# A change to a kernel

A Trainium2 kernel in Tile. Each change is traced through the code before it is run; then its result is given, and at the end why.

## The inputs

From the reference program:

~~~python
D_MODEL = 1024
BATCH = 1
SEQ = 256
DEPTH = 2
CHUNK = 64
N_A_LAYERS = DEPTH // 2
N_B_LAYERS = DEPTH - N_A_LAYERS
A_HEADS = 8
A_HEAD_K = 128
A_HEAD_V = 128
A_QK_WIDTH = A_HEADS * A_HEAD_K
A_V_WIDTH = A_HEADS * A_HEAD_V
A_CONV = 4
A_CONV_WIDTH = 2 * A_QK_WIDTH + A_V_WIDTH
A_IN_WIDTH = 2 * A_QK_WIDTH + 2 * A_V_WIDTH + 2 * A_HEADS
B_HEADS = 16
B_HEAD_DIM = 64
B_WIDTH = B_HEADS * B_HEAD_DIM
LEFT_CHUNKS = 8
BAND = (LEFT_CHUNKS + 1) * CHUNK
REL_CLIP = 256
FFN_DIM = 2816
FFN_CONV = 3
EPS = 1e-6
NEG_INF = -1e30
DEPTH_2 = 1
CTX_LEN = 256
GRID_W = 64
RET_HEADS = 4
RET_DK = 128
RET_DV = 128
RET_CHUNK = 128
RET_W = RET_HEADS * RET_DV
RET_SCALE = RET_DK ** -0.5
ATT_HEADS = 8
ATT_KV_HEADS = 2
ATT_GROUP = ATT_HEADS // ATT_KV_HEADS
ATT_HD = 64
ATT_W = ATT_HEADS * ATT_HD
ATT_SCALE = ATT_HD ** -0.5
Q_BLOCK = 128
MIX_W = RET_W + ATT_W
D_FF = 4 * D_MODEL
ROPE_BASE = 10000.0
RQ_OFF = 0
RK_OFF = RQ_OFF + RET_HEADS * RET_DK
RG_OFF = RV_OFF + RET_W
def setup_inputs(seed=0):
    out = dict(first_inputs(seed))
    for name, value in second_inputs(seed + 1).items():
        if name != "x":
            out[name + "_2"] = value
    return out
def setup_inputs(seed=0):
    import zlib
    import numpy as np
    out = dict(_drawn_inputs(seed))
    spreads = {}
    factors = {'a_out_norm': 4.377,
     'kv_norm': 8.0,
     'b_norm': 8.0,
     'b_rel_bias': 4.945,
     'f_norm': 2.922,
     'f_conv_b': 5.925,
     'final_norm': 2.784,
     'norm1_g_2': 8.0,
     'norm2_g_2': 8.0,
     'ret_gn_g_2': 8.0,
     'q_norm_g_2': 8.0,
     'k_norm_g_2': 8.0,
     'final_norm_g_2': 2.738}
    for name, (base, spread) in spreads.items():
        noise = np.random.default_rng([zlib.crc32(name.encode()), seed]).standard_normal(out[name].shape)
        drawn = base * np.exp(spread * noise) if base else spread * noise
        out[name] = jnp.asarray(drawn.astype(out[name].dtype))
    for name, factor in factors.items():
        out[name] = (out[name] * factor).astype(out[name].dtype)
    return out
~~~

## The kernel

This version passes the check below. Parts that the changes do not touch are left out, as marked.

~~~python
from contextlib import ExitStack, contextmanager
import numpy as np
import concourse.bass as bass
import concourse.tile as tile
from concourse import bacc, mybir
from concourse._compat import with_exitstack
from concourse.bass_utils import run_bass_kernel_spmd
F32 = mybir.dt.float32
F32R = mybir.dt.float32r
AF = mybir.ActivationFunctionType
ALU = mybir.AluOpType
AX = mybir.AxisListType
PSUM = bass.MemoryType.PSUM
S = 256
D = 1024
KD = 8
FF = 2816
KF = 22
FF2 = 4096
EPS = 1e-6
NVW = 1
XGN = (4, 3, 4)
PARTS = 4
KROLE = "rp:a,kp:z,kk:p,kq:p,vp:a"
# ... lines 25 to 31 stand in the diff
_off = 0
for _n, _w in [("gains", 72), ("a_conv", 96), ("a_on", 1), ("A_log", 8), ("ba_bias", 1), ("ba_sgn", 1),
               ("f_conv0", 132), ("f_conv1", 132), ("f_b0", 44), ("f_b1", 44), ("b_mod", 48),
               ("gn", 4), ("qg", 64), ("kg", 64), ("rate", 8)]:
    COLS[_n] = (_off, _w)
    _off += _w
NPAR = _off
NPAR0 = COLS["f_conv0"][0]
CMAT = ["tri", "suf", "maskM", "maskA", "lo16"]
def const_mats():
# ... lines 42 to 49 left out
    return np.ascontiguousarray(np.concatenate([m[n] for n in CMAT], axis=1))
def rope_consts():
# ... lines 52 to 58 left out
    aa = np.concatenate([row[:, None] * af, col[:, None] * af], axis=-1)
# ... lines 60 to 63 left out
    tab = np.concatenate(out, axis=-1)
    return np.ascontiguousarray(tab.reshape(2, 128, 384).transpose(1, 0, 2))
# ... lines 66 to 75 left out
def prep(x, a_norm, a_w_in, a_conv, a_A_log, a_dt_bias, a_out_norm, a_w_out, kv_norm, w_kv, b_norm,
# ... lines 77 to 91 left out
    parts = [col(a_norm[0]), col(f_norm[0]), col(f_norm[1]), col(kv_norm), col(b_norm[0]),
# ... lines 93 to 96 left out
    d["par"] = np.ascontiguousarray(np.concatenate(parts, axis=1))
    d["cm"] = const_mats()
    d["ident"] = np.eye(128, dtype=np.float32)
    d["rope"] = rope_consts()
# ... lines 101 to 104 left out
    d["w_a"] = units(np.concatenate([w[:, 1024:2048], w[:, 0:1024], w[:, 2048:4096]], axis=1), 256)
    d["w_ba"] = units(w[:, 4096:4112], 16)[0]
    d["w_ao"] = units(a_w_out[0], 256)
    for l in range(2):
        u = f_w_up[l].reshape(D, 2, KF, 128).transpose(0, 2, 1, 3).reshape(D, 2 * FF)
# ... lines 110 to 127 left out
    d["w_mod"] = np.ascontiguousarray(w_mod_2[0].T).reshape(48, 128, D)
# ... lines 129 to 131 left out
    aq = w[:, 2048:2560].reshape(D, 2, 4, 64).transpose(0, 2, 1, 3).reshape(D, 512)
    d["w_in2"] = units(np.concatenate([w[:, :2048], aq, w[:, 2560:]], axis=1), 256)
    wo = w_out_2[0]
    ao = wo[512:].reshape(2, 4, 64, D).transpose(1, 0, 2, 3).reshape(512, D)
    d["w_o2"] = units(np.concatenate([wo[:512], ao], axis=0), 256)
# ... lines 137 to 141 left out
def tile_kernel(ctx: ExitStack, tc: tile.TileContext, I: dict, out: bass.AP):
    nc = tc.nc
    V, A, T, G = nc.vector, nc.scalar, nc.tensor, nc.gpsimd
    tables = {AF.Silu: "silu_and_others", AF.Exp: "natural_log_exp_and_others",
# ... lines 146 to 150 left out
    def act(out, in_, func, **kw):
        def chain(i):
            if state["last"] is not None:
                tc.add_manual_dep(i.ins, state["last"].name, mybir.DependencyInfo(
                    mybir.DependencyClass.NoSync, mybir.DependencyReason.DATA), reason="table sets")
            state["last"] = i.ins
        name = tables.get(func)
        if name and name != state["set"]:
            chain(A.preload_act_table_set(name))
            state["set"] = name
        i = A.activation(out, in_, func, **kw)
        if name:
            chain(i)
        return i
    cst = ctx.enter_context(tc.tile_pool(name="cst", bufs=1))
    rawp = ctx.enter_context(tc.tile_pool(name="rawp", bufs=3))
    hip = ctx.enter_context(tc.tile_pool(name="hip", bufs=3))
    lop = ctx.enter_context(tc.tile_pool(name="lop", bufs=3))
    hp = ctx.enter_context(tc.tile_pool(name="hp", bufs=1))
    tp = ctx.enter_context(tc.tile_pool(name="tp", bufs=2))
    cur = {}
    pspool = ctx.enter_context(tc.tile_pool(name="ps", bufs=1, space=PSUM))
    used = {b: b for b in range(8)}
    def bank(role):
        b = min(cur["banks"][role], key=used.get)
        used[b] = max(used.values()) + 1
        return f"b{b}"
    def roles(**num):
        free = sorted(used, key=used.get)
        cur["banks"], cur["roles"] = {}, {}
        for role, (n, names) in num.items():
            cur["banks"][role], free = free[:n], free[n:]
            cur["roles"].update({name: role for name in names})
    def axp(shape, name="ax"):
        return pspool.tile(shape, F32, name=name, tag=bank(cur["roles"][name]))
    def mmp(name="mm"):
        return axp([128, 2, S], name)
# ... lines 188 to 191 left out
    def pc(name, i=0, n=1):
        o = COLS[name][0] + i
        return par0[:, o:o + n] if o < NPAR0 else par[:, o - NPAR0:o - NPAR0 + n]
# ... lines 195 to 198 left out
    G.memset(ones, 1.0)
    epst = cst.tile([128, 1], F32, name="epst", tag="epst")
    G.memset(epst, EPS)
    modp = ctx.enter_context(tc.tile_pool(name="modp", bufs=1))
    mod = modp.tile([128, 48], F32, name="mod", tag="mod")
    modc = modp.tile([128, 16], F32, name="modc", tag="modc")
    ident = modp.tile([128, 128], F32, name="ident", tag="ident")
    def bc_mid(ap, n):
        return ap.unsqueeze(1).to_broadcast([ap.shape[0], n, ap.shape[1]])
    def wload(src, kt, c, parts=1, before=None, dve=False, site=None):
        pool = min(POOLS.get(site, 0), kt)
        raw = rawp.tile([128, kt, c], F32, name="raw", tag="raw")
        hi = hip.tile([128, kt, c], F32R, name="whi", tag="whi")
        lo = lop.tile([128, kt, c], F32R, name="wlo", tag="wlo")
        for i in range(parts):
            ks = slice(i * kt // parts, (i + 1) * kt // parts)
            if before:
                before(i)
            nc.sync.dma_start(out=raw[:, ks], in_=src.rearrange("p (k c) -> p k c", k=kt)[:, ks])
            (V.tensor_copy if dve else A.copy)(hi[:, ks], raw[:, ks])
            cut = (i + 1) * kt // parts - (pool // parts)
            for E, a, b in ((V, i * kt // parts, cut), (G, cut, (i + 1) * kt // parts)):
                if a < b:
                    cur["lo"] = E.tensor_tensor(out=lo[:, a:b], in0=raw[:, a:b], in1=hi[:, a:b], op=ALU.subtract)
        return hi, lo
    def mm3(ps, lh, ll, rh, rl, first, last):
        T.matmul(ps, lh, rh, start=first, stop=False)
        T.matmul(ps, lh, rl, start=False, stop=False)
        T.matmul(ps, ll, rh, start=False, stop=last)
    def proj_T(w, x, kt=KD, c=256):
        (wh, wl), (xh, xl) = w, x
        ps = mmp()
        for j in range(c // 128):
            for k in range(kt):
                cs = slice(j * 128, j * 128 + 128)
# ... lines 234 to 236 left out
    def steps_T(w, x, ps, c=256):
        (wh, wl), (xh, xl) = w, x
        for j in range(c // 128):
            for k in range(KD):
                cs = slice(j * 128, j * 128 + 128)
                mm3(ps[:, j, :], wh[:, k, cs], wl[:, k, cs], xh[:, k, :], xl[:, k, :],
                    k == 0, k == KD - 1)
                if j + 1 < c // 128 or k + 1 < KD:
                    yield
    def steps_N(w, x, ps):
        (wh, wl), (xh, xl) = w, x
        for t in range(2):
            ts = slice(t * 128, t * 128 + 128)
            for k in range(KD):
                T.matmul(ps[:, t, :], xh[:, k, ts], wh[:, k, :], start=k == 0, stop=False)
                T.matmul(ps[:, t, :], xh[:, k, ts], wl[:, k, :], start=False, stop=False)
                T.matmul(ps[:, t, :], xl[:, k, ts], wh[:, k, :], start=False, stop=k == KD - 1)
                if not t or k + 1 < KD:
                    yield
    def proj_first(w, x, n=S):
        (wh, wl), (xh, xl) = w, x
        pj = [mmp().rearrange("p a b -> p (a b)")[:, 0:n] for _ in range(2)]
        for k in range(KD):
            for j in range(2):
                cs = slice(j * 128, j * 128 + 128)
                mm3(pj[j], wh[:, k, cs], wl[:, k, cs], xh[:, k, :], xl[:, k, :], k == 0, k == KD - 1)
        return pj
    def proj_N(w, x):
        (wh, wl), (xh, xl) = w, x
        ps = mmp()
        for t in range(2):
            ts = slice(t * 128, t * 128 + 128)
            for k in range(KD):
                T.matmul(ps[:, t, :], xh[:, k, ts], wh[:, k, :], start=k == 0, stop=False)
                T.matmul(ps[:, t, :], xh[:, k, ts], wl[:, k, :], start=False, stop=False)
                T.matmul(ps[:, t, :], xl[:, k, ts], wh[:, k, :], start=False, stop=k == KD - 1)
        return ps
    def sumsq_add(acc, src, first, scale=None):
        n = src.shape[1]
        dst = acc if first else tp.tile([128, 2, S], F32, name="sq", tag="sq")[:, 0:n]
        if scale is None:
            act(dst, src, AF.Square)
# ... lines 279 to 283 left out
    def rstd_of(ps, n, shape, tag="rstd", bufs=1, pool=None, late=False):
        y = tp.tile(shape, F32, name="ry", tag="ry" + tag, bufs=bufs)
        act(y, ps, AF.Ln, bias=epst, scale=1.0 / n)
        act(y, y, AF.Exp, scale=-0.5)
# ... lines 288 to 295 left out
        V.scalar_tensor_tensor(out=t, in0=ps, scalar=n * EPS, in1=t, op0=ALU.add, op1=ALU.mult)
        V.tensor_scalar(out=t, in0=t, scalar1=-0.5 / n, scalar2=1.5, op0=ALU.mult, op1=ALU.add)
        V.tensor_tensor(out=t, in0=t, in1=y, op=ALU.mult)
        return t
    def fold(acc):
        V.tensor_tensor(out=acc[:, 0, :], in0=acc[:, 0, :], in1=acc[:, 1, :], op=ALU.add)
    def sumsq_last(acc, src, j, scale=None):
# ... lines 303 to 306 left out
        ps = axp([128, S], name)
# ... lines 308 to 355 left out
            (G if p < POOLS.get("X" + gname, 0) else V).tensor_tensor(out=xl[:, 2 * p:2 * p + 2, :], in0=xn, in1=xh[:, 2 * p:2 * p + 2, :],
                            op=ALU.subtract)
        return xh, xl
    def residual(h, u, ps, gate, js=(0, 1)):
# ... lines 360 to 376 left out
    def out_start(wname, x):
        w = wload(I[wname][0], KD, 256, site=f"{wname}0")
        pj = [mmp(), mmp()]
        seen = []
        def feed(*ks):
            for k in ks:
                seen.append(k)
                for j in range(2):
                    cs = slice(j * 128, j * 128 + 128)
                    mm3(pj[j][:, j, :], w[0][:, k, cs], w[1][:, k, cs], x[0][:, k, :], x[1][:, k, :],
                        len(seen) == 1, len(seen) == KD)
            return pj
        return feed
# ... lines 390 to 408 left out
    def delta(h):
# ... lines 410 to 413 left out
        with tc.tile_pool(name="dr", bufs=1, space=bass.MemoryType.DRAM) as dr, \
                tc.tile_pool(name="ph0", bufs=1) as ph, tc.tile_pool(name="ph0b", bufs=2) as pb:
# ... lines 416 to 446 left out
            sm = [128, 2, 16]
# ... lines 448 to 521 left out
            Xa = ph.tile([64, 16, 64], F32, name="X", tag="X")
# ... lines 523 to 560 left out
            def tokens(u):
# ... lines 562 to 566 left out
                for j in range(2):
                    for c in range(2):
                        hd = 2 * u + j
# ... lines 570 to 575 left out
                for j in range(2):
                    hd = 2 * u + j
# ... lines 578 to 585 left out
            def system(hg, c):
# ... lines 587 to 591 left out
                for hh in range(4):
                    hd = hg * 4 + hh
# ... lines 594 to 600 left out
                tri_ = ph.tile([128, 16, 16], F32, name="T", tag="bar")
# ... lines 602 to 647 left out
            def upper16():
                pp = axp(blk, "pp")
# ... lines 650 to 666 left out
            def upper32():
                pp = axp(blk, "pp")
# ... lines 669 to 680 left out
            def upper64(c):
                pp = axp([64, 8, 64], "pp")
# ... lines 683 to 685 left out
            def value(u):
# ... lines 687 to 694 left out
                for j in range(2):
                    for c in range(2):
                        hd = 2 * u + j
# ... lines 698 to 700 left out
            def chain(name, f, hg, dst, eng=A.copy):
                ps = axp(kv4, name)
                for hh in range(4):
                    ops = f(hh, 4 * hg + hh)
# ... lines 705 to 760 left out
    def conv_ffn(h, acc, xg, l, nxt, also, also_up, done=None):
        roles(mm=(7, ("mm",)), a=(1, ("ax",)))
        with tc.tile_pool(name=f"pf{l}", bufs=1) as ph, tc.tile_pool(name=f"pf{l}b", bufs=2) as pb:
# ... lines 764 to 768 left out
            for c in range(KF):
# ... lines 770 to 774 left out
                for j in range(2):
                    ch = j * KF + c
                    act(y[:, j, :], ps[:, j, :], AF.Identity, scale=pc(f"f_conv{l}", 88 + ch),
                                 bias=pc(f"f_b{l}", ch))
# ... lines 779 to 782 left out
                sg = pb.tile([128, S], F32, name="fsg", tag="fsg")
# ... lines 784 to 791 left out
    def down(wname, kt, x, h, gate=None, nxt=None, also=None, done=None):
        if not done:
            xg = xg_tiles() if nxt is not None else None
            acc = tp.tile([128, 2, S], F32, name="acc", tag="acc", bufs=1)
        xh, xl = x
        for u in range(4):
            pj = [mmp(), mmp()] if u in (0, 3) else [mmp()] * 2
            for i in range(4):
                j, b = (i // 2, i % 2) if u else (i % 2, i // 2)
                wh, wl = wload(I[wname][2 * (2 * u + j) + b], kt, 128, site=f"{wname}{4 * u + i}")
# ... lines 802 to 814 left out
    def chunk_attention(h, acc, xg):
        roles(mm=(3, ("mm",)), s=(2, ("sp",)), p=(2, ("pp",)), o=(1, ("op", "ax")))
        with tc.tile_pool(name="pa", bufs=1) as ph, tc.tile_pool(name="pab", bufs=2) as pb:
            ps0 = proj_first(wload(I["w_k"][0], KD, 256, site="k0"), xg)
            rstd = rstd_fin(acc)
            rcol = ph.tile([128, 2], F32, name="rcol", tag="rcol")
            rps = axp([128, 2])
# ... lines 822 to 828 left out
            vt = ph.tile([128, 2, D], F32, name="vt", tag="vt")
            oh = ph.tile([128, KD, S], F32R, name="oh", tag="oh")
            ol = ph.tile([128, KD, S], F32R, name="ol", tag="ol")
            for j in range(2):
                V.tensor_tensor(out=kT[:, j, :], in0=ps0[j], in1=rstd, op=ALU.mult)
            def key(u):
                ps = mmp()
                yield from steps_T(wload(I["w_k"][u], KD, 256, site=f"k{u}"), xg, ps)
                for j in range(2):
                    V.tensor_tensor(out=kT[:, 2 * u + j, :], in0=ps[:, j, :], in1=rstd, op=ALU.mult)
                yield
            def query(u):
                ps = mmp()
                yield from steps_T(wload(I["w_q"][u], KD, 256, site=f"q{u}"), xq, ps)
                A.copy(qT[:, 2 * u:2 * u + 2, :], ps)
                yield
            def value(u):
                ps = mmp()
                yield from steps_N(wload(I["w_v"][u], KD, 256, site=f"v{u}"), xg, ps)
                for t in range(2):
                    act(vt[:, t, 256 * u:256 * u + 256], ps[:, t, :], AF.Identity, scale=rcol[:, t:t + 1])
                yield
            def products():
                for step in L1UNITS.split()[1:]:
                    yield from {"K": key, "Q": query, "V": value}[step[0]](int(step[1]))
            stream = products()
            def fill(n):
                for _ in range(n):
                    next(stream, None)
            es = [slice(0, 64), slice(64, 128)]
            prob = {}
            def scores(cn):
                rb = pb.tile([128, 2, 384], F32, name="rb", tag="rb")
                nc.sync.dma_start(out=rb, in_=I["rb"][:, 2 * cn:2 * cn + 2, :])
                sps = [axp([128, 384], "sp") for _ in range(2)]
                for q, n in ((0, 128), (128, 256)):
                    for e, pr in enumerate(es):
                        T.matmul(sps[e][:, q:q + n], qT[pr, cn, q:q + 128], kT[pr, cn, 0:n],
                                 start=True, stop=True)
                prob[cn] = []
                for e in range(2):
                    s = pb.tile([128, 384], F32, name="s", tag="s", bufs=4)
                    V.scalar_tensor_tensor(out=s, in0=sps[e], scalar=0.125, in1=rb[:, e, :],
                                           op0=ALU.mult, op1=ALU.add)
                    mx = pb.tile([128, 2], F32, name="mx", tag="mx", bufs=4)
                    sm = pb.tile([128, 2], F32, name="sm", tag="sm", bufs=4)
                    for i, c in enumerate((slice(0, 128), slice(128, 384))):
                        V.tensor_reduce(out=mx[:, i:i + 1], in_=s[:, c], axis=AX.X, op=ALU.max, negate=True)
                        act(s[:, c], s[:, c], AF.Exp, bias=mx[:, i:i + 1], accum_out=sm[:, i:i + 1])
                    V.reciprocal(sm, sm)
                    for i, c in enumerate((slice(0, 128), slice(128, 384))):
                        V.tensor_scalar(out=s[:, c], in0=s[:, c], scalar1=sm[:, i:i + 1], scalar2=None,
                                        op0=ALU.mult)
                    prob[cn].append(s)
            pts = {}
            def transposed(cn):
                pts[cn] = []
                for e in range(2):
                    pp = axp([128, 384], "pp")
                    for j in range(3):
                        T.transpose(pp[:, 128 * j:128 * j + 128], prob[cn][e][:, 128 * j:128 * j + 128], ident)
                    pt = pb.tile([128, 384], F32, name="pt", tag=f"pt{e}")
                    A.copy(pt, pp)
                    pts[cn].append(pt)
            def weighted(cn):
                op = axp([128, S], "op")
                for q, t, c, first, last in ((0, 0, 0, True, True), (128, 0, 128, True, False),
                                             (128, 1, 256, False, True)):
                    for e, pr in enumerate(es):
                        vc = slice(cn * 128 + 64 * e, cn * 128 + 64 * e + 64)
                        T.matmul(op[pr, q:q + 128], vt[:, t, vc], pts[cn][e][:, c:c + 128],
                                 start=first, stop=last)
                A.copy(oh[:, cn, :], op)
                V.tensor_tensor(out=ol[:, cn, :], in0=op, in1=oh[:, cn, :], op=ALU.subtract)
            with tc.manual_schedule(engines={mybir.EngineType.PE}):
                fill(70)
                feed = None
                for n in range(8):
                    scores(n)
                    if n == 7:
                        feed = out_start("w_bo", (oh, ol))
                        feed(0, 1, 2, 3, 4)
                    else:
                        fill(5)
                    if n:
                        transposed(n - 1)
                        feed(5) if feed else fill(4)
                        weighted(n - 1)
                    else:
                        fill(4)
                    if n < 7:
                        fill(7)
                transposed(7)
                feed(6)
                weighted(7)
                first = feed(7)
            return out_residual("w_bo", (oh, ol), h, nxt=gain("f_norm1", 0, 8), first=first)
    def modulation(pool, cb, order):
        raws = []
        def load(j):
            raw = pool.tile([128, D], F32, name="mraw", tag="mraw", bufs=3)
            i = nc.sync.dma_start(out=raw, in_=I["w_mod"][j])
            if cur["lo"] is not None:
                after(i, cur["lo"])
            raws.append(raw)
        for j in order[:2]:
            load(j)
        for n, j in enumerate(order):
            lo = cur["lo"]
            if j < 16:
                junk = tp.tile([128, D], mybir.dt.bfloat16, name="junk", tag="sq")
                after(V.scalar_tensor_tensor(out=junk, in0=raws[n], scalar=1.0, in1=cb["cc"], op0=ALU.mult,
                                             op1=ALU.mult, accum_out=modc[:, j:j + 1]), lo)
            after(V.scalar_tensor_tensor(out=raws[n], in0=raws[n], scalar=1.0, in1=cb["c"], op0=ALU.mult,
                                         op1=ALU.mult, accum_out=mod[:, j:j + 1]), lo)
            if n + 2 < len(order):
                load(order[n + 2])
            yield
    def bg(n):
        for _ in range(n):
            next(cur["bg"], None)
    def mod_gain(pool, gname, m, i):
        gm = pool.tile([128, 8], F32, name="gm", tag="gm" + gname + str(i))
        V.scalar_tensor_tensor(out=gm, in0=m[:, 8 * i:8 * i + 8], scalar=1.0, in1=gain(gname, 0, 8),
                               op0=ALU.add, op1=ALU.mult)
        return gm
    cx = {}
    def context_split(ph):
        cT = ph.tile([128, KD, S], F32, name="cT", tag="xh")
        nc.sync.dma_start(out=cT, in_=I["ctxT"])
        V.tensor_tensor(out=modc, in0=modc, in1=pc("b_mod", 0, 16), op=ALU.add)
# ... lines 960 to 963 left out
        cx["x"] = split_mod(xg_tiles(), cT, rstd_fin(acc), mod_gain(ph, "norm1", modc, 1), modc)
    def context(ph):
        cx["kT"] = ph.tile([128, 4, S], F32, name="ckT", tag="ckT")
        cx["v"] = ph.tile([128, 2, 512], F32, name="cv", tag="ckv")
        cx["kall"] = ph.tile([128, 512], F32, name="kall", tag="kall")
        cx["vall"] = ph.tile([128, 4, 128], F32, name="vall", tag="vall")
    def tok_transpose(dst, src, n, name="tt"):
        ps = axp([128, n, S], name)
        for j in range(n):
            for t in range(2):
                T.transpose(ps[:, j, t * 128:t * 128 + 128], src[:, t, j * 128:j * 128 + 128], ident)
        A.copy(dst, ps)
    def head_rstd(pool, ps, n, tag):
# ... lines 977 to 979 left out
        V.tensor_reduce(out=ss, in_=sq.rearrange("p t (n d) -> p t n d", d=64), axis=AX.X, op=ALU.add)
        return rstd_of(ss, 64, [128, 2, n], "h" + tag)
    def rope(pool, ps, cos, sin, n, d, r=None):
        hf = d // 2
        x = ps.rearrange("p t (n d) -> p t n d", d=d)
        shp = [128, 2, n, d]
        if r is not None:
            xr = tp.tile(shp, F32, name="xr", tag="xn")
            V.tensor_tensor(out=xr, in0=x, in1=r.unsqueeze(3).to_broadcast(shp), op=ALU.mult)
            x = xr
        o = pool.tile([128, 2, n * d], F32, name="rot", tag="rot", bufs=2)
        o4 = o.rearrange("p t (n d) -> p t n d", d=d)
        V.tensor_tensor(out=o4, in0=x, in1=cos.unsqueeze(2).to_broadcast(shp), op=ALU.mult)
        b = tp.tile(shp, F32, name="rb", tag="sq")
        hs = [128, 2, n, hf]
        V.tensor_tensor(out=b[:, :, :, 0:hf], in0=x[:, :, :, hf:d],
                        in1=sin[:, :, 0:hf].unsqueeze(2).to_broadcast(hs), op=ALU.mult)
        V.tensor_tensor(out=b[:, :, :, hf:d], in0=x[:, :, :, 0:hf],
                        in1=sin[:, :, hf:d].unsqueeze(2).to_broadcast(hs), op=ALU.mult)
        V.tensor_tensor(out=o4, in0=o4, in1=b, op=ALU.add)
        return o
    def second(h, accs, mx):
        with tc.tile_pool(name="pt", bufs=1) as ph, tc.tile_pool(name="ptb", bufs=2) as pb:
            roles(mm=(2, ("mm",)), t=(1, ("tt", "ax")), s=(2, ("sp", "rs")), p=(2, ("pp", "ro", "rt")),
                  o=(1, ("op",)))
            rp = ph.tile([128, 2, 384], F32, name="rope", tag="rope")
            nc.sync.dma_start(out=rp, in_=I["rope"])
            rcos, rsin, acos, asin = (rp[:, :, 0:128], rp[:, :, 128:256], rp[:, :, 256:320],
# ... lines 1008 to 1013 left out
            r2 = rstd_of(ms, D, [128, S], pool=ph)
# ... lines 1015 to 1017 left out
            x2 = [mx.tile([128, KD, S + 2], F32R, name=n, tag=n) for n in ("x2h", "x2l")]
# ... lines 1019 to 1022 left out
            for u in range(2):
                ps = proj_N(wload(I["w_in2"][2 + u], KD, 256, site=f"c{2 + u}"), cx["x"])
                k = pb.tile([128, 2, 256], F32, name="ck", tag="rot")
                A.copy(k, ps)
                tok_transpose(cx["kT"][:, 2 * u:2 * u + 2, :], k, 2)
            for u in range(2):
                ps = proj_N(wload(I["w_in2"][4 + u], KD, 256, site=f"c{4 + u}"), cx["x"])
                A.copy(cx["v"][:, :, 256 * u:256 * u + 256], ps)
            ps = proj_N(wload(I["w_in2"][10], KD, 256, site="c10"), cx["x"])
            A.copy(cx["vall"][:, 0:2, :], ps[:, :, 128:256])
            r = head_rstd(ph, ps[:, :, 0:128], 2, "k")
            kc = pb.tile([128, 2, 2, 64], F32, name="kc", tag="rot")
            V.tensor_tensor(out=kc, in0=ps[:, :, 0:128].rearrange("p t (n d) -> p t n d", d=64),
                            in1=r.unsqueeze(3).to_broadcast([128, 2, 2, 64]), op=ALU.mult)
            kg4 = pc("kg", 0, 64).unsqueeze(1).to_broadcast([128, 4, 64])
            V.tensor_tensor(out=kc.rearrange("p t n d -> p (t n) d"),
                            in0=kc.rearrange("p t n d -> p (t n) d"), in1=kg4, op=ALU.mult)
# ... lines 1040 to 1051 stand in the diff
            y = ph.tile([128, 8], F32, name="lgy", tag="lgy")
            u1 = ph.tile([128, 8], F32, name="lgu", tag="lgu")
            act(y, pc("rate", 0, 8), AF.Exp)
            V.tensor_scalar(out=u1, in0=y, scalar1=-1.0, scalar2=1.0, op0=ALU.mult, op1=ALU.add)
            V.scalar_tensor_tensor(out=y, in0=u1, scalar=-1.0, in1=y, op0=ALU.add, op1=ALU.add)
            act(lg, u1, AF.Ln)
            V.reciprocal(u1, u1)
            V.tensor_tensor(out=y, in0=y, in1=u1, op=ALU.mult)
            V.tensor_tensor(out=lg, in0=lg, in1=y, op=ALU.subtract)
            lns = ph.tile([128, 1], F32, name="lns", tag="lns")
            G.memset(lns, float(np.log(128.0 ** -0.5)))
            nlg = ph.tile([128, 8], F32, name="nlg", tag="nlg")
            V.tensor_scalar(out=nlg, in0=lg, scalar1=-1.0, scalar2=None, op0=ALU.mult)
            lgc = ph.tile([128, 8], F32, name="lgc", tag="lgc")
            V.tensor_scalar(out=lgc, in0=lg, scalar1=256.0, scalar2=float(np.log(128.0 ** -0.5)),
                            op0=ALU.mult, op1=ALU.add)
            rqT = ph.tile([128, 4, S], F32, name="rqT", tag="rqT")
            rkT = ph.tile([128, 4, S], F32, name="rkT", tag="rkT")
            rv = ph.tile([128, 2, 512], F32, name="rv", tag="rv")
            sg = ph.tile([128, 2, 512], F32, name="sg", tag="sg")
            aqT = ph.tile([128, 4, S], F32, name="aqT", tag="aqT")
# ... lines 1073 to 1100 stand in the diff
                gl = pb.tile(c2, F32, name="gl", tag="gl")
                gx = pb.tile(c2, F32, name="gx", tag="gx")
                gt = tp.tile(c2, F32, name="gt", tag="xn")
                act(gt, ds[:, 1], AF.Identity, scale=gb)
                V.scalar_tensor_tensor(out=gl, in0=ds[:, 0], scalar=gf, in1=gt, op0=ALU.mult, op1=ALU.add)
                act(gl, gl, AF.Exp, bias=lns)
                for j in range(2):
                    dj = gl[:, j, 128 * j:128 * j + 128]
                    V.scalar_tensor_tensor(out=dj, in0=ident, scalar=128.0 ** -0.5, in1=dj,
                                           op0=ALU.mult, op1=ALU.add)
                gt = tp.tile(c2, F32, name="gt", tag="xn")
                act(gx, ds[:, 2], AF.Exp, scale=gf, bias=lgc[:, hd:hd + 1])
# ... lines 1113 to 1119 stand in the diff
                    rs = axp(c2, "rs")
                    for j in range(2):
# ... lines 1122 to 1127 stand in the diff
                    for j in range(4):
                        vv = cx["v"][:, j, vc] if j < 2 else rv[:, j - 2, vc]
                        T.matmul(ro[:, t, :], sT[:, j, 128 * t:128 * t + 128], vv,
                                 start=j == 0, stop=j == 3)
                mu = pb.tile([128, 2], F32, name="mu", tag="mu")
                V.tensor_reduce(out=mu, in_=ro, axis=AX.X, op=ALU.add)
                V.tensor_scalar(out=mu, in0=mu, scalar1=-1.0 / 128, scalar2=None, op0=ALU.mult)
                oc = pb.tile([128, 2, 128], F32, name="oc", tag="oc")
                os_ = tp.tile([128, 2, 128], F32, name="os", tag="sq")
                va = pb.tile([128, 2], F32, name="va", tag="va")
                for t in range(2):
                    act(oc[:, t, :], ro[:, t, :], AF.Identity, bias=mu[:, t:t + 1])
                    act(os_[:, t, :], oc[:, t, :], AF.Square, accum_out=va[:, t:t + 1])
                r = rstd_of(va, 128, [128, 2], "g", bufs=2)
# ... lines 1142 to 1195 stand in the diff
            V.tensor_tensor(out=x2[1][:, :, S:S + 2], in0=sh, in1=x2[0][:, :, S:S + 2], op=ALU.subtract)
            h, acc, _ = out_residual("w_o2", (oh, ol), h, mod[:, 16:24], gm2, [t[:, :, 0:S] for t in x2], first)
            return h, acc, x2, gm2
    def mlp(h, acc, xg, gm2):
        roles(mm=(7, ("mm",)), a=(1, ("ax",)))
        with tc.tile_pool(name="pm", bufs=1) as ph:
            pj = proj_first(wload(I["w_f1"][0], KD, 256, site="f10"), xg, S + 2)
            rstd = rstd_fin(acc)
# ... lines 1204 to 1206 left out
            for u in range(16):
                us = slice(2 * u, 2 * u + 2)
                r = tp.tile([128, 2, S], F32, name="rl", tag="sq")
                if u < XGN[2]:
                    if u:
                        pj = proj_first(wload(I["w_f1"][u], KD, 256, site=f"f1{u}"), xg, S + 2)
                    for j in range(2):
                        b = ph.tile([128, 1], F32, name="shb", tag="shb", bufs=2)
                        V.tensor_copy(b, pj[j][:, S:S + 1])
                        V.tensor_tensor(out=r[:, j, :], in0=pj[j][:, 0:S], in1=rstd, op=ALU.mult)
                        act(r[:, j, :], r[:, j, :], AF.Relu, bias=b)
                else:
                    act(r, proj_T(wload(I["w_f1"][u], KD, 256, site=f"f1{u}"), x), AF.Relu)
                act(r, r, AF.Square)
                A.copy(hh_[:, us, :], r)
                V.tensor_tensor(out=hl_[:, us, :], in0=r, in1=hh_[:, us, :], op=ALU.subtract)
            def done(k0, n):
                ks = slice(k0, k0 + n)
# ... lines 1225 to 1230 left out
                for k in range(k0, k0 + n):
                    act(h[:, k, :], h[:, k, :], AF.Identity, scale=gain("final2", k))
            acc = tp.tile([128, 2, S], F32, name="acc", tag="acc", bufs=1)
            down("w_f2", 16, (hh_, hl_), h, mod[:, 40:48], done=done)
            ss = axp([128, S])
            for i in range(2):
                T.matmul(ss, ones, acc[:, i, :], start=i == 0, stop=i == 1)
            rstd = rstd_of(ss, D, [128, S], late=True)
            for p in range(4):
                us = slice(2 * p, 2 * p + 2)
                (G if p == 1 else V).tensor_tensor(out=h[:, us, :], in0=h[:, us, :], in1=bc_mid(rstd, 2), op=ALU.mult)
                nc.sync.dma_start(out=out[:, us, :], in_=h[:, us, :])
    h, acc, xg = delta(h)
    with tc.tile_pool(name="macc", bufs=1) as mp:
        cb = {}
        for n in ("c", "cc"):
            cb[n] = mp.tile([128, D], F32, name=n + "b", tag=n + "b")
            nc.sync.dma_start(out=cb[n], in_=I[n + "b"])
            act(cb[n], cb[n], AF.Silu)
        cur["bg"] = modulation(mp, cb, [*range(16, 32), *range(0, 9), *range(32, 44), *range(9, 16), *range(44, 48)])
# ... lines 1251 to 1253 left out
        nx = ctx.enter_context(tc.tile_pool(name="nx", bufs=1, side="right"))
        accs = [p.tile([128, 2, S], F32, name="acc", tag="acc", bufs=1) for p in (tp, nx)]
# ... lines 1256 to 1259 left out
                    sumsq_add(a, hs, k0 == 0, g)
                else:
                    sumsq_last(a, hs, k0 % 2, g)
        conv_ffn(h, acc, xg, 1, None,
                             lambda ph, i: context_split(ph) if i == 9 else bg(i < 7 or i > 11),
                             lambda i: bg(4 < i < 17), done)
        V.tensor_tensor(out=mod, in0=mod, in1=pc("b_mod", 0, 48), op=ALU.add)
    with tc.tile_pool(name="mx", bufs=1) as mx:
# ... lines 1268 to 1274 stand in the diff
    with tile.TileContext(nc) as tc:
        tile_kernel(tc, I, o)
    return nc
def kernel(**inputs):
    d = prep(**{k: np.asarray(v) for k, v in inputs.items()})
    nc = build(d, (128, KD, S))
    r = run_bass_kernel_spmd(nc, [d], core_ids=[0])
    o = r.results[0]["out_0_dram"]
    return np.ascontiguousarray(o.transpose(2, 1, 0)).reshape(1, S, D)
~~~

## The check

Each version is built for the chip and then run in the instruction-level simulator with its race detector on. The run must end, and the outputs must be finite and agree with the reference within bounds. A version can fail by a data race, a semaphore race, a deadlock, NaN or inf, wrong values, a read of memory that it has not written, or a refusal by the build. The simulator fills memory that was never written with NaN and refuses most reads of bytes that still belong to an earlier tile. Tile gives a tile its slot at its first write; tiles of one tag take their slots in the order in which the code first writes them, while other ready work may be reordered; a deadlock over slots is found when the kernel is built.

## Change 1, to the kernel above

~~~diff
--- before.py
+++ after.py
@@ -25,7 +25,9 @@
 LORDER = "K0 T0 K1 D01 D00 K2 X T1 T2 D10 D11 K3 T3 B M00 M10 M01 M11 I Q0 Q1 Q2 Q3 J C0 V2 C1 W L1 V0 U1 V1 L3 V3 U3 L6 G0 U6 G1 G3 S0 S3 S1 u0 w0 G2 s0 u1 o0 w1 s1 v0 v1 p0 S2 N00 N01 o1 p1 O0 N10 N11 O1"
 L1UNITS = "K0 V0 K1 Q0 V1 Q1 K2 Q2 V2 K3 Q3 V3"
 POOLS = {}
-ORDER = "D0 K0 G0 V1 K1 G1 KV K2 D1 V0 R0 D2 Q0 R1 K3 A10 A11 D3 A00 A01 Q1 R2 R3 A20 A21 A30 A31 F01234567"
+UNITS2 = "K2 V0 Q1 G0 K1 K3 V1 G1"
+WAIT2 = 9
+JOBS2 = "A00 A01 A10 A11 R0 R1 A20 A21 A30 A31 R2 R3"
 GAINS = ["a_norm", "f_norm0", "f_norm1", "kv_norm", "b_norm", "final_norm",
          "norm1", "norm2", "final2"]
 COLS = {}
@@ -1040,12 +1042,14 @@
             tok_transpose(cx["kall"][:, 0:256].unsqueeze(1), kc.rearrange("p t n d -> p t (n d)"), 1)
             qtab = ph.tile([128, 2, 2, 64], F32, name="qtab", tag="qtab")
             ktab = ph.tile([128, 2, 2, 64], F32, name="ktab", tag="ktab")
-            for tab, gn in ((qtab, "qg"), (ktab, "kg")):
+            qg8 = ph.tile([128, 64], F32, name="qg8", tag="qg8")
+            V.tensor_scalar(out=qg8, in0=pc("qg", 0, 64), scalar1=0.125, scalar2=None, op0=ALU.mult)
+            for tab, gt in ((qtab, qg8), (ktab, pc("kg", 0, 64))):
                 for o in (0, 32):
                     V.tensor_tensor(out=tab[:, 0, :, o:o + 32], in0=acos[:, :, o:o + 32],
-                                    in1=bc_mid(pc(gn, o, 32), 2), op=ALU.mult)
+                                    in1=bc_mid(gt[:, o:o + 32], 2), op=ALU.mult)
                     V.tensor_tensor(out=tab[:, 1, :, o:o + 32], in0=asin[:, :, o:o + 32],
-                                    in1=bc_mid(pc(gn, 32 - o, 32), 2), op=ALU.mult)
+                                    in1=bc_mid(gt[:, 32 - o:64 - o], 2), op=ALU.mult)
             ds = ph.tile([128, 3, 2, S], F32, name="ds", tag="ds")
             nc.sync.dma_start(out=ds, in_=I["dist"])
             lg = ph.tile([128, 8], F32, name="lg", tag="lg")
@@ -1073,28 +1077,40 @@
             oh = xgp.tile([128, KD, S], F32R, name="oh", tag="xgh")
             ol = xgp.tile([128, KD, S], F32R, name="ol", tag="xgl")
             c2 = [128, 2, S]
+            later = []
+            def unit(c, name):
+                ps = mmp()
+                yield from steps_N(wload(I["w_in2"][c], KD, 256, site=f"i{c}"), x, ps)
+                cur["ps"] = ps
             def ret_qk(u):
-                ps = proj_N(wload(I["w_in2"][u], KD, 256, site=f"i{u}"), x)
-                o = rope(pb, ps, rcos, rsin, 2, 128)
+                yield from unit(u, "K")
+                o = rope(pb, cur["ps"], rcos, rsin, 2, 128)
                 dst = rkT if u >= 2 else rqT
-                tok_transpose(dst[:, 2 * (u % 2):2 * (u % 2) + 2, :], o, 2)
+                later.append([WAIT2, lambda: tok_transpose(dst[:, 2 * (u % 2):2 * (u % 2) + 2, :], o, 2)])
+                yield
             def ret_v(u):
-                ps = proj_N(wload(I["w_in2"][4 + u], KD, 256, site=f"i{4 + u}"), x)
-                A.copy(rv[:, :, 256 * u:256 * u + 256], ps)
+                yield from unit(4 + u, "V")
+                A.copy(rv[:, :, 256 * u:256 * u + 256], cur["ps"])
+                yield
             def ret_gate(u):
-                ps = proj_N(wload(I["w_in2"][6 + u], KD, 256, site=f"i{6 + u}"), x)
-                act(sg[:, :, 256 * u:256 * u + 256], ps, AF.Silu)
+                yield from unit(6 + u, "G")
+                act(sg[:, :, 256 * u:256 * u + 256], cur["ps"], AF.Silu)
+                yield
             def att_kv():
-                ps = proj_N(wload(I["w_in2"][10], KD, 256, site="i10"), x)
+                yield from unit(10, "KV")
+                ps = cur["ps"]
                 A.copy(cx["vall"][:, 2:4, :], ps[:, :, 128:256])
                 r = head_rstd(ph, ps[:, :, 0:128], 2, "k")
                 o = rope(pb, ps[:, :, 0:128], ktab[:, 0], ktab[:, 1], 2, 64, r)
-                tok_transpose(cx["kall"][:, 256:512].unsqueeze(1), o, 1)
+                later.append([WAIT2, lambda: tok_transpose(cx["kall"][:, 256:512].unsqueeze(1), o, 1)])
+                yield
             def att_q(u):
-                ps = proj_N(wload(I["w_in2"][8 + u], KD, 256, site=f"i{8 + u}"), x)
+                yield from unit(8 + u, "Q")
+                ps = cur["ps"]
                 r = head_rstd(ph, ps, 4, "q")
                 o = rope(pb, ps, qtab[:, 0], qtab[:, 1], 4, 64, r)
-                tok_transpose(aqT[:, 2 * u:2 * u + 2, :], o, 2)
+                later.append([WAIT2, lambda: tok_transpose(aqT[:, 2 * u:2 * u + 2, :], o, 2)])
+                yield
             dec = {}
             def ret_decay(hd):
                 gf, gb = lg[:, hd:hd + 1], lg[:, 4 + hd:5 + hd]
@@ -1113,7 +1129,8 @@
                 act(gt, ds[:, 2], AF.Exp, scale=nlg[:, 4 + hd:5 + hd], bias=lgc[:, 4 + hd:5 + hd])
                 (G if POOLS.get(f"gx{hd}") else V).tensor_tensor(out=gx, in0=gx, in1=gt, op=ALU.add)
                 dec[hd] = gl, gx
-            def retention(hd):
+            ret = {}
+            def ret_scores(hd):
                 gl, gx = dec[hd]
                 sT = pb.tile([128, 4, S], F32, name="sT", tag="sT", bufs=1)
                 for b, (kT, gg) in enumerate(((cx["kT"], gx), (rkT, gl))):
@@ -1122,6 +1139,9 @@
                         T.matmul(rs[:, j, :], kT[:, hd, 128 * j:128 * j + 128], rqT[:, hd, :],
                                  start=True, stop=True)
                     V.tensor_tensor(out=sT[:, 2 * b:2 * b + 2, :], in0=rs, in1=gg, op=ALU.mult)
+                ret[hd] = sT
+            def ret_sum(hd):
+                sT = ret[hd]
                 ro = axp([128, 2, 128], "ro")
                 vc = slice(128 * hd, 128 * hd + 128)
                 for t in range(2):
@@ -1142,54 +1162,98 @@
                 for t in range(2):
                     V.scalar_tensor_tensor(out=oc[:, t, :], in0=oc[:, t, :], scalar=r[:, t:t + 1],
                                            in1=sg[:, t, vc], op0=ALU.mult, op1=ALU.mult)
+                ret[hd] = oc
+            def ret_end(hd):
+                oc = ret[hd]
                 rt = axp([128, S], "rt")
                 for t in range(2):
                     T.transpose(rt[:, 128 * t:128 * t + 128], oc[:, t, :], ident)
                 act(oh[:, hd, :], rt, AF.Identity, scale=pc("gn", hd))
                 V.scalar_tensor_tensor(out=ol[:, hd, :], in0=rt, scalar=pc("gn", hd), in1=oh[:, hd, :],
                                        op0=ALU.mult, op1=ALU.subtract)
-            ops = {}
-            def attention(pr, t):
+            ops, prob, pts = {}, {}, {}
+            es = [slice(0, 64), slice(64, 128)]
+            def att_scores(pr, t):
+                sps = [axp([128, 512], "sp") for _ in range(2)]
+                for e in range(2):
+                    T.matmul(sps[e], aqT[es[e], pr, 128 * t:128 * t + 128], cx["kall"][es[e], :],
+                             start=True, stop=True)
+                prob[pr, t] = []
+                for e in range(2):
+                    mx = pb.tile([128, 1], F32, name="mx2", tag="mx2", bufs=4)
+                    V.tensor_reduce(out=mx, in_=sps[e], axis=AX.X, op=ALU.max, negate=True)
+                    s = pb.tile([128, 512], F32, name="s2", tag="s2", bufs=4)
+                    sm = pb.tile([128, 1], F32, name="sm2", tag="sm2", bufs=4)
+                    act(s, sps[e], AF.Exp, bias=mx, accum_out=sm)
+                    V.reciprocal(sm, sm)
+                    V.tensor_scalar(out=s, in0=s, scalar1=sm, scalar2=None, op0=ALU.mult)
+                    prob[pr, t].append(s)
+            def att_turn(pr, t):
+                pts[pr, t] = []
+                for e in range(2):
+                    pp = axp([128, 4, 128], "pp")
+                    for j in range(4):
+                        T.transpose(pp[:, j, :], prob[pr, t][e][:, 128 * j:128 * j + 128], ident)
+                    pt = pb.tile([128, 4, 128], F32, name="pt2", tag=f"pt2{e}")
+                    A.copy(pt, pp)
+                    pts[pr, t].append(pt)
+            def att_sum(pr, t):
                 if not t:
                     ops[pr] = axp([128, S], "op")
                 op = ops[pr]
-                pts = []
-                for e in range(2):
-                    es = slice(64 * e, 64 * e + 64)
-                    sp = axp([128, 512], "sp")
-                    T.matmul(sp, aqT[es, pr, 128 * t:128 * t + 128], cx["kall"][es, :],
-                             start=True, stop=True)
-                    mx = pb.tile([128, 1], F32, name="mx2", tag="mx2", bufs=4)
-                    V.tensor_reduce(out=mx, in_=sp, axis=AX.X, op=ALU.max)
-                    V.tensor_scalar(out=mx, in0=mx, scalar1=-0.125, scalar2=None, op0=ALU.mult)
-                    s = pb.tile([128, 512], F32, name="s2", tag="s2", bufs=3)
-                    sm = pb.tile([128, 1], F32, name="sm2", tag="sm2", bufs=4)
-                    act(s, sp, AF.Exp, bias=mx, scale=0.125, accum_out=sm)
-                    V.reciprocal(sm, sm)
-                    V.tensor_scalar(out=s, in0=s, scalar1=sm, scalar2=None, op0=ALU.mult)
-                    pp = axp([128, 4, 128], "pp")
-                    for j in range(4):
-                        T.transpose(pp[:, j, :], s[:, 128 * j:128 * j + 128], ident)
-                    pt = pb.tile([128, 4, 128], F32, name="pt2", tag=f"pt2{e}")
-                    A.copy(pt, pp)
-                    pts.append(pt)
                 for j in range(4):
                     for e in range(2):
-                        es = slice(64 * e, 64 * e + 64)
-                        T.matmul(op[es, 128 * t:128 * t + 128], cx["vall"][:, j, es], pts[e][:, j, :],
-                                 start=j == 0, stop=j == 3)
+                        T.matmul(op[es[e], 128 * t:128 * t + 128], cx["vall"][:, j, es[e]],
+                                 pts[pr, t][e][:, j, :], start=j == 0, stop=j == 3)
                 if t:
                     A.copy(oh[:, 4 + pr, :], op)
                     V.tensor_tensor(out=ol[:, 4 + pr, :], in0=op, in1=oh[:, 4 + pr, :], op=ALU.subtract)
             gm2 = mod_gain(mx, "norm2", mod, 4)
-            feed = None
-            run = {"D": ret_decay, "G": ret_gate, "K": ret_qk, "V": ret_v, "Q": att_q, "R": retention, "A": attention}
-            for step in ORDER.split():
-                if step[0] == "F":
-                    feed = feed or out_start("w_o2", (oh, ol))
-                    first = feed(*[int(c) for c in step[1:]])
-                else:
-                    att_kv() if step == "KV" else run[step[0]](*[int(c) for c in step[1:]])
+            def products():
+                for step in ["KV", "Q0", "K0", *UNITS2.split()]:
+                    if step == "KV":
+                        yield from att_kv()
+                    else:
+                        yield from {"K": ret_qk, "V": ret_v, "G": ret_gate, "Q": att_q}[step[0]](int(step[1]))
+            stream = products()
+            def settle():
+                for d in list(later):
+                    d[0] -= 1
+                    if d[0] <= 0:
+                        later.remove(d)
+                        d[1]()
+            def fill(n):
+                for _ in range(n):
+                    next(stream, None)
+                    settle()
+            parts = {"A": (att_scores, att_turn, att_sum), "R": (ret_scores, ret_sum, ret_end)}
+            jobs = JOBS2.split()
+            def part(i, p):
+                if 0 <= i < len(jobs):
+                    parts[jobs[i][0]][p](*[int(c) for c in jobs[i][1:]])
+            ret_decay(0)
+            with tc.manual_schedule(engines={mybir.EngineType.PE}):
+                fill(48)
+                feed = None
+                for i in range(len(jobs) + 2):
+                    if i in (1, 7, 8):
+                        ret_decay({1: 1, 7: 2, 8: 3}[i])
+                    part(i, 0)
+                    if i < len(jobs):
+                        fill(4)
+                    else:
+                        feed = feed or out_start("w_o2", (oh, ol))
+                        first = feed(*((4, 5) if i == len(jobs) else (6, 7)))
+                    part(i - 1, 1)
+                    if i < len(jobs):
+                        fill(3)
+                    else:
+                        first = feed(*((0, 1) if i == len(jobs) else (2,)))
+                    part(i - 2, 2) if i > 1 and jobs[i - 2][0] == "R" else None
+                    part(i - 1, 2) if i and i <= len(jobs) and jobs[i - 1][0] == "A" else None
+                    if i < len(jobs):
+                        fill(4)
+                first = feed(3)
             x2 = [mx.tile([128, KD, S + 2], F32R, name=n, tag=n) for n in ("x2h", "x2l")]
             sh = mod[:, 24:32].unsqueeze(2).to_broadcast([128, KD, 2])
             A.copy(x2[0][:, :, S:S + 2], sh)
@@ -1268,7 +1332,7 @@
         h, acc, xg, gm2 = second(h, accs, mx)
         mlp(h, acc, xg, gm2)
 def build(d, out_shape):
-    nc = bacc.Bacc("TRN2", target_bir_lowering=False, num_devices=1)
+    nc = bacc.Bacc("TRN2", target_bir_lowering=False, num_devices=1, dynamic_dma_scratch_size=1024)
     I = {k: nc.dram_tensor(k, v.shape, mybir.dt.from_np(v.dtype), kind="ExternalInput").ap()
          for k, v in d.items()}
     o = nc.dram_tensor("out_0_dram", out_shape, F32, kind="ExternalOutput").ap()
~~~

### Trace

1. Hunks in order.
 - Constants: `ORDER` gives way to `UNITS2`, `WAIT2 = 9` and `JOBS2`.
 - Tables: new `qg8` [128,64] in `ph`; `qtab` is built from it.
 - Units: `unit` yields through `steps_N`, with post-work after it. Transposes are queued in `later`. Buffers touched: `rqT`, `rkT`, `rv`, `sg`, `aqT`, `cx["kall"]`, `cx["vall"]`.
 - Retention: split into `ret_scores`, `ret_sum`, `ret_end`. `sT` stays at bufs=1.
 - Attention: split into `att_scores`, `att_turn`, `att_sum`. `s2` goes from bufs 3 to 4, and the softmax scale moves into q.
 - Driver: `products`, `settle`, `fill`, `part`, with the PE queue in manual order.
 - `build`: `dynamic_dma_scratch_size=1024`.

2. Scaling. Is 0.125 applied exactly once? `qg8` = qg × 0.125 feeds both `tab[:, 0]` and `tab[:, 1]` of `qtab`, so q is scaled. `act(s, sps[e], AF.Exp, bias=mx, ...)` has no scale, and `mx` is the negated max of scores that are already scaled. `head_rstd` acts on the unscaled `ps`. The slice `gt[:, 32 - o:64 - o]` gives 32:64 for o=0 and 0:32 for o=32, as `pc(gn, 32 - o, 32)` did. `gt` is later rebound inside `ret_decay`, which is a separate scope. Closed: the same mathematics.

3. Steps per unit. `steps_N` yields 8 times for t=0 and 7 times for t=1, since the last k of t=1 does not yield. The 16th `next` therefore runs the last matmuls and the post-work, then meets the unit's own `yield`. Each unit takes 16 nexts. Numbering nexts from 1, units finish at:
 - KV 16, Q0 32, K0 48 (exactly `fill(48)`);
 - K2 64, V0 80, Q1 96, G0 112, K1 128, K3 144, V1 160, G1 176.
 The 12 job trips give 48 + 12·11 = 180 nexts, so the stream is exhausted before `out_start`.

4. Delayed transposes. `settle` runs after the same `next` that appended the entry, so the first decrement takes 9 to 8 at once. The entry fires 8 nexts later: KV 24, Q0 40, K0 56, K2 72, Q1 104, K1 136, K3 152. `later` is walked as a copy, and each lambda closes over its own generator's `o`, `u` and `dst`. The next `rot` tile comes at least 16 nexts after the previous one, so `bufs=2` holds.

5. Are score operands written before they are read? Trip i starts at 48 + 11i.
 - A00 at 48: `aqT[:,0:2]` at 40, `kall` at 24. Closed.
 - R0 at 92: `rqT` 56, `rkT` 72. R1 at 103: the same tiles. Closed.
 - A20 at 114: needs Q1 at 104. Closed.
 - R2 at 158: K1 at 136, K3 at 152. Closed.

6. Are `ret_sum` operands written before they are read? The function now contains the sum over `rv` and also, through its kept lines, `V.scalar_tensor_tensor(out=oc[:, t, :], ..., in1=sg[:, t, vc], ...)`. The next added line, `ret[hd] = oc`, and then `def ret_end(hd)` show that the gate multiply belongs to part 1, not part 2.
 `part(i - 1, 1)` for R0 (job 4) runs in trip i=5 after `part(5, 0)` and `fill(4)`, with 48 + 55 + 4 = 107 nexts done. `rv[:, :, 0:256]` was written at 80. `sg[:, :, 0:256]` is written by `act(sg[:, :, 256 * u:256 * u + 256], cur["ps"], AF.Silu)` of G0, at next 112.
 The read is thus issued 5 nexts ahead of the write.

7. Can anything else write `sg` earlier, or can the scheduler mend the order? `sg` is made by `ph.tile([128, 2, 512], ..., tag="sg")`, and `ret_gate` is its only printed writer. The lines between its creation and the driver all stand in the kernel or the diff. Dependencies follow the traced order: with the read first, the later write waits on the read and the read waits on nothing. The manual schedule covers PE only and does not alter that. At next 107 G0 has issued 11 of its 16 steps, and its Silu has not been traced at all. `sg` has had no write of any kind, so the tile does not even have a slot yet.

8. Other jobs. R1's sum runs in trip 6 after `fill(4)`, at 118, after G0 at 112: fine. R2's sum runs in trip 11, at 48 + 121 + 4 = 173. G1 writes `sg[:, :, 256:512]` at 176, so hd 2 has the same fault. R3's sum runs in trip 12, at 180: fine. The finding repeats for the first head of each pair.

9. `sT` with bufs=1. R1's scores are issued at trip 5 before R0's sum, so does the second `sT` block the PE? R1's `rs` matmuls use the two `s` banks and need no `sT`. The DVE writes of R1's `sT` wait for R0's `ro` matmuls, which come next on the PE after `fill(4)`. Those need R0's `sT`, already written in trip 4, and a `p` bank. DVE work for the fill is independent and may be ordered ahead, because DVE is not in the manual schedule. No cycle is visible.

10. Remaining resources.
 - `s2`: two jobs of two tiles live at once equal bufs=4.
 - `pt2e`: one job's pair is used before the next pair.
 - `gl`/`gx` bufs=2: `ret_decay(2)` at i=7 follows R0 and R1 scores at i=4 and 5; `ret_decay(3)` at i=8 likewise.
 - `op`: each pair finishes both t before the next pair starts.
 - Output feeds: chunks 4,5 then 6,7 come after A31's sum at trip 10; 0,1 after R0/R1 ends at trips 6 and 7; 2 after R2's end at trip 12; 3 after R3's end at trip 13. `len(seen) == KD` is reached at chunk 3.
 - SBUF: `qg8` adds 256 B and `s2` 2 KiB per partition. The smaller scratch request points the other way. The Trainium skill's SBUF page ties this carveout to software descriptor rings, and the printed DMAs are issued from `nc.sync`, so those do not need it.

11. Weighing. The certain fault is the gate read in `ret_sum(0)` at next 107, against its only write at next 112. It does not depend on schedule, since no edge can make the read follow a write traced after it. If the read were let through it would yield NaN, but the access to unwritten memory comes first. The forecast is a read of never-written memory.

Verdict before the run: it reads memory that it has not written, or goes out of bounds (chance of passing: 4 in 100).

### Result

The version read memory that it had not written, or went out of bounds.

~~~text
RuntimeError: Attempt to read data for sbuf tensor sg_8777 (id: 840) accessed memory that's potentially conflicting with
  - hidh_6106 (line 769, id: 570)
~~~

## Trying a fix

Steps 6 and 8 found it: `sg_8777` is the gate read in `ret_sum` at next 107, before G0's Silu at 112, over bytes last held by `hidh_6106`; R2 repeats it, 173 against 176. The prefill can grow by 5; moving G0 ahead of Q1 alone would make A20 read `aqT` too early.

~~~diff
--- before.py
+++ after.py
@@ -1234,5 +1234,5 @@
             ret_decay(0)
             with tc.manual_schedule(engines={mybir.EngineType.PE}):
-                fill(48)
+                fill(53)
                 feed = None
                 for i in range(len(jobs) + 2):
~~~

Trip i now starts at 53 + 11i. R0's sum comes at 53 + 55 + 4 = 112, just after G0's Silu, and R2's at 178, after G1 at 176. Every other reader only moves later, no tile is added, and the extra `next` calls past 176 are harmless. R1's `sT` write still has to wait for R0's sum, as it did when the build passed. The remaining risk is a fault in code that the stopped run never reached. Chance of passing: 87 in 100.

The patched version passed the check.

The pass confirms the cause: R0's sum now follows G0's Silu at 112 and R2's comes at 178 after 176. The patch cures the fault; no chip run was made. R0's margin is zero nexts. Five filler steps move ahead of A00, leaving trip 11 two real steps instead of seven. Moving the gate multiply into `ret_end` would, by count, serve too.

## Why change 1 failed

The deciding rule is Tile's: a dependency follows traced order, so nothing makes the read of `sg` wait for a write traced after it. Before the change `ORDER` put G0 before R0 and G1 before R2, and each unit ran whole. A chip would be harmed too, since old bytes would enter the gate product; not run.

The trace in hindsight. Step 6 decided it, with the gate multiply placed in `ret_sum` by the added `ret[hd] = oc`. One remark does not fit the message: step 11 says that the read, if let through, would yield NaN, but the message points to bytes of the earlier tile `hidh`, so old data is what it would likely return. Steps 3, 4 and 8 hold by recount. The second fault of step 8, for head 2, is real by the code, though the run stopped at one message; the patched version removes both at once, so no run tested either alone. The patched version, which keeps the parts of steps 9 and 10 on `sT` and space, ran without a deadlock or a refusal.

To carry over. When products are spread as filler between jobs, count the filler steps to each producer's write and to each consumer's read, including late operands such as a gate multiplied in the middle part of a split job.
